# Hybrid transformer block: gated delta and top-k attention branches, FFN, layer norms

A Trainium2 kernel in Tile, and a series of changes to it. Each change is traced through the code, then its result is given.

The kernel runs one transformer block on 256 tokens of width 2048. Most weights stream from HBM through the four-slot `raw`, `hi` and `lo` tags of `wp`; each fp32 weight is split into two F32R parts and multiplied in three partial products, and some pairs of weight chunks use a seven-product scheme (`seven_pair`) on precomputed sums and forms. Small Python generators, advanced by `tick()`, interleave the branch work with these weight loops. PE and SP follow the order of the code, while the other engines are scheduled by priority. Two PSUM pools of four banks, `acc` and `aux`, hold the sums, and SBUF tiles follow one another on shared tags, where a slot passes on only after the last access to its holder.

## The inputs

The reference program's inputs, by name, type and shape:

~~~text
x: float32 [1, 256, 2048]
rel_bias: float32 [32, 8]
w_in: float32 [1, 2048, 11864]
conv_w: float32 [1, 4, 3072]
a_log: float32 [1, 8]
dt_bias: float32 [1, 8]
gdn_norm_w: float32 [1, 128]
w_branch_a: float32 [1, 1024, 2048]
w_branch_b: float32 [1, 1024, 2048]
w_out: float32 [1, 2048, 2048]
ln1_g: float32 [1, 2048]
ln1_b: float32 [1, 2048]
w_ffn_in: float32 [1, 2048, 11264]
w_ffn_out: float32 [1, 5632, 2048]
ln2_g: float32 [1, 2048]
ln2_b: float32 [1, 2048]
~~~

## The kernel

This version passes the check below. Parts that the changes do not touch are left out, as marked.

~~~python
import math
from contextlib import ExitStack
import concourse.bass as bass
import concourse.tile as tile
from concourse import mybir
from concourse._compat import with_exitstack
F32 = mybir.dt.float32
F32R = mybir.dt.float32r
U32 = mybir.dt.uint32
AF = mybir.ActivationFunctionType
OP = mybir.AluOpType
AX = mybir.AxisListType
PSUM = bass.MemoryType.PSUM
DRAM = bass.MemoryType.DRAM
P = 128
S = 256
D = 2048
KT = D // P
H = 8
NTB = S // P
D_FF = 5632
FT = D_FF // P
ALPHA = 2.0 ** 0.25
LN_EPS = 1e-5
RMS_EPS = 1e-6
HD_SCALE = 128 ** -0.5
BIG = 1e30
TAKEN = -3e38
TOPK = 64
LEAD = 70
LN1_AHEAD = ((20, 20, 20), (38, 32, 22))
X1T_WAIT = ((5, 1, 1, 1), (6, 1, 2, 2))
INV_WAIT = 6
VT_WAIT = 6
WQ = ((3, 5, 7, 9, 10, 12, 13, 16, 17, 19), (3, 5, 7, 8, 10, 12, 13, 16))
GQ = ((2, 4, 6), (2, 4, 6), (0, 2, 4, 6), (2, 4, 6))
GO = (range(8), range(8), (1, 3, 2, 4, 5, 6, 0, 7), range(8))
ZQ = (2, 4, 6)
ZO = (0, 1, 3, 2, 4, 5, 6, 7)
OQ = (2, 4, 6)
WALL = sorted({*WQ[0], *WQ[1]})
FQ = ((4, 6), *[(2, 4, 6)] * 9)
OUT_AT = (8, 9, 10)
LN2_LOAD = (5, 7, 9, 11)
FETCH = (6, 8, 11, 14, 15, 18)
HELD = 4
N_WARM = 9
C_ID, C_TRI, C_ONE, C_M1, C_M2, C_M3, C_LV, C_SH = 0, 128, 256, 384, 512, 640, 768, 960
C_N = 1088
@with_exitstack
def block_kernel(ctx: ExitStack, tc: tile.TileContext, xT, x, cpack, onehot, relb, convw, alog, dtb, gnw,
                 ws, wws, win, wz, wgt, wba, wbb, woa, wob, wfi, wfg, wfo, ln1g, ln1b, ln2g, ln2b, out):
    nc = tc.nc
    cst = ctx.enter_context(tc.tile_pool(name="cst", bufs=1, side="left"))
    wp = ctx.enter_context(tc.tile_pool(name="wp", bufs=4, side="left"))
    sm = ctx.enter_context(tc.tile_pool(name="sm", bufs=1, side="left"))
    acc = ctx.enter_context(tc.tile_pool(name="acc", bufs=4, space=PSUM))
    aux = ctx.enter_context(tc.tile_pool(name="aux", bufs=4, space=PSUM))
    dr = ctx.enter_context(tc.tile_pool(name="dr", bufs=1, space=DRAM))
    def ps_aux():
        return aux.tile([P, 512], F32, name="aux", tag="aux")
    def ps_acc():
        return acc.tile([P, 512], F32, name="acc", tag="acc")
    ident = cst.tile([P, P], F32, name="ident")
    ctx.enter_context(tc.manual_schedule(engines={mybir.EngineType.PE, mybir.EngineType.SP}))
    def chunk(src, pool=None, lead=LEAD):
        n = src.shape[1]
        pool = pool or wp
        with tc.high_priority(offset=lead):
            raw = wp.tile([P, n], F32, name="raw", tag="raw")
            nc.sync.dma_start(raw, src)
            hi = pool.tile([P, n], F32R, name="hi", tag="hi")
            nc.scalar.copy(hi, raw)
            lo = pool.tile([P, n], F32R, name="lo", tag="lo")
# ... lines 75 to 78 left out
    clock = [0]
    def start(gen, at_once=False):
        chains.append([gen, clock[0] + (next(gen) if at_once else 0)])
    def tick():
        clock[0] += 1
        for ch in list(chains):
            wait = ch[1]
            if isinstance(wait, str):
                if wait not in done or done[wait] >= clock[0]:
                    continue
            elif wait > clock[0]:
                continue
            try:
                n = next(ch[0])
            except StopIteration:
                chains.remove(ch)
                continue
            ch[1] = n if isinstance(n, str) else clock[0] + n
    def event(name):
        done[name] = clock[0]
    def finish():
        while chains:
            tick()
# ... lines 102 to 116 left out
    def group_ws(srcs):
        pss = [ps_acc(), ps_acc()]
        for ci, src in enumerate(srcs):
# ... lines 120 to 122 left out
            for kk in range(4):
                k = 4 * ci + kk
                cs = [slice(c * P, (c + 1) * P) for c in range(2)]
                for c in range(2):
                    nc.tensor.matmul(pss[c], hv[:, kk, cs[c]], X2[k // 4][:, k % 4], start=(k == 0), stop=False,
                                     skip_group_check=True)
                for c in range(2):
                    nc.tensor.matmul(pss[c][:, :S], lv[:, kk, cs[c]], xh[:, k, :], start=False, stop=(k == KT - 1),
                                     skip_group_check=True)
            tick()
        return pss
    def join(dst, ps):
        t = p1.tile([P, S], F32, name="half2", tag="half2", bufs=2)
        nc.scalar.copy(t, ps[:, S:])
        nc.vector.tensor_add(dst, ps[:, :S], t)
    def xs_mm(ps, hi, lo, ci, n, lh, ll, tb):
        hv = hi.rearrange("p (k c) -> p k c", k=2)
        lv = lo.rearrange("p (k c) -> p k c", k=2)
        for kk in range(2):
            k = 2 * ci + kk
            xh = lh[:, k, tb * P:(tb + 1) * P]
            xl = ll[:, k, tb * P:(tb + 1) * P]
            nc.tensor.matmul(ps, xh, hv[:, kk], start=(k == 0), stop=False)
            nc.tensor.matmul(ps, xh, lv[:, kk], start=False, stop=False)
            nc.tensor.matmul(ps, xl, hv[:, kk], start=False, stop=(k == 2 * n - 1))
    def block_xs(srcs, lh, ll, ps=ps_acc):
        pss = [ps(), ps()]
        for ci, src in enumerate(srcs):
            hi, lo = chunk(src)
            for tb in range(NTB):
                xs_mm(pss[tb], hi, lo, ci, len(srcs), lh, ll, tb)
            tick()
        return pss
# ... lines 156 to 172 left out
    def split(hi, lo, src):
        nc.scalar.copy(hi, src)
        nc.vector.tensor_sub(lo, src, hi.bitcast(F32))
    def bc(ap, shape):
        return ap.to_broadcast(shape)
    def mm3(o, sh, sl, hi, lo, first, last):
        nc.tensor.matmul(o, sh, hi, start=first, stop=False)
        nc.tensor.matmul(o, sh, lo, start=False, stop=False)
        nc.tensor.matmul(o, sl, hi, start=False, stop=last)
    def pair_chunks(src, q, pool=None):
        return [chunk(src[2 * q + j], pool) for j in range(2)]
    def plain(bank, cks, sh, sl, q, j, n, tb, last, first=False):
        k = 2 * q + (j + n) % 2
        ts = slice(tb * P, tb * P + P)
        hi, lo = cks[j]
        cs = slice(n * 512, (n + 1) * 512)
        mm3(bank[2 * tb + n], sh[:, k, ts], sl[:, k, ts], hi[:, cs], lo[:, cs], first and j == 0, last and j == 1)
    def plain_pair(bank, src, sh, sl, q, first, last):
        cks = pair_chunks(src, q)
        for j in range(2):
            for n in range(2):
                for tb in range(NTB):
                    plain(bank, cks, sh, sl, q, j, n, tb, last, first)
            tick()
    def hl_parts(v, hi, lo):
        nc.scalar.copy(hi, v)
        nc.vector.tensor_sub(lo, v, hi.bitcast(F32))
        return [(hi[:, i:i + 512], lo[:, i:i + 512]) for i in range(0, v.shape[1], 512)]
    def sum13(t, ra, rb):
        nc.vector.tensor_tensor(t.rearrange("p (a n) -> p a n", a=2), ra.rearrange("p (a n) -> p a n", a=2),
                                bc(rb[:, None, 512:], [P, 2, 512]), op=OP.add)
    def sum24(t, t13, ra, rb):
        nc.vector.tensor_add(t[:, :512], t13[:, :512], ra[:, 512:])
        nc.vector.tensor_add(t[:, 512:], t[:, :512], rb[:, :512])
    def early_sums(src, q, home, ready):
        ra, rb = home("wraw"), home("wraw")
        nc.sync.dma_start(ra, src[2 * q])
        nc.sync.dma_start(rb, src[2 * q + 1])
        yield 2
        t13, t24 = home("wt"), home("wt")
        sum13(t13, ra, rb)
        yield 1
        sum24(t24, t13, ra, rb)
        yield 1
        t1, t3 = hl_parts(t13, home("thi"), home("tlo"))
        yield 1
        t2, t4 = hl_parts(t24, home("thi"), home("tlo"))
        ready[q] = t1, t2, t3, t4
    def seven_pair(bank, wbank, src, sh, sl, q, form, home, first, last, ready={}):
# ... lines 222 to 227 left out
        else:
            with tc.high_priority(offset=LEAD):
                ra = home("wraw")
                nc.sync.dma_start(ra, src[2 * q])
                rb = wp.tile([P, 1024], F32, name="raw", tag="raw")
                nc.sync.dma_start(rb, src[2 * q + 1])
                form = form(q)
                def chunk_parts(v):
                    n = v.shape[1]
                    return hl_parts(v, *(wp.tile([P, n], F32R, name=t, tag=t) for t in ("hi", "lo")))
# ... lines 238 to 251 left out
        mm3(wbank[3], *form(0), *t1, first, last)
        mm3(wbank[2], *form(2), *t3, first, last)
        mm3(wbank[1], *form(1), *t2, first, last)
        mm3(bank[2], sh[:, kb, t1s], sl[:, kb, t1s], *t4, False, False)
        tick()
    def forms(g, a1, a2, b1, b2):
        nc.vector.tensor_sub(g[0], a2, b2)
        nc.vector.tensor_sub(g[1], a1, g[0])
        nc.vector.tensor_sub(g[2], a2, a1)
        nc.vector.tensor_sub(g[3], b1, g[1])
    padp = ctx.enter_context(tc.tile_pool(name="padp", bufs=1, side="right"))
    pad = padp.tile([P, 24], F32, name="pad")
    nc.vector.memset(pad, 0.0)
    pads = sm.tile([P, 16], F32, name="pads")
    nc.vector.memset(pads, 0.0)
    xs_ = ExitStack()
    xpool = xs_.enter_context(tc.tile_pool(name="xp", bufs=1, side="right"))
    X2 = [xpool.tile([P, KT // 4, 2, S], F32R, name=f"X2_{i}") for i in range(4)]
    XH = [t[:, :, 0] for t in X2]
    XL = [t[:, :, 1] for t in X2]
    class KV:
        def __init__(self, tiles):
            self.t = tiles
        def __getitem__(self, idx):
            p, k, r = idx
            return self.t[k // 4][p, k % 4, r]
    xh, xl = KV(XH), KV(XL)
    rp = ctx.enter_context(tc.tile_pool(name="rp", bufs=1, side="left", reuse_waits="tile"))
    ph1 = ExitStack()
    p1 = ph1.enter_context(tc.tile_pool(name="p1", bufs=1, side="left"))
    def T(name, shape, dtype=F32, tag=None):
        return p1.tile(shape, dtype, name=name, tag=tag or name)
    s_kT, s_qT = (rp.tile([P, H, S], F32, name=n, tag=f"x1_{tb}") for tb, n in enumerate(("s_kT", "s_qT")))
    s_vT = T("s_vT", [P, H, S])
    s_rv = T("s_rv", [P, NTB, H, P])
    s_mn = T("s_mn", [P, NTB, H, P])
    s_u = T("s_u", [P, NTB * H, P])
    s_t = T("s_t", [P, NTB * H, P])
    s_in = T("s_in", [P, NTB, H, P])
    s_bm = T("s_bm", [P, H, S])
    s_e = T("s_e", [P, 2, H, P])
    s_ak = T("s_ak", [P, 1024])
    s_sq = T("s_sq", [P, 1024])
    first_ = [T(n, [P, H * S], F32R, tag=t) for n, t in (("wsh", "oh_"), ("wsl", "ol_"))]
    mnv = s_mn.rearrange("p a h d -> p (a h) d")
    kbv = s_t.rearrange("p (h t) d -> p h (t d)", h=H)
    cp = T("cp", [P, C_N - P])
    alog_t = T("alog", [P, H])
    dtb_t = T("dtb", [P, H])
    cw = T("cw", [P, 24, 4])
    gnw_t = T("gnw", [P, 1])
    oneh = s_e.rearrange("p a h d -> p (a h d)")
    def C(o, n=P, p=P):
        return cp[:p, o - P:o - P + n]
    def t16(name):
        return T(name, [P, NTB, H])
    bidx = [0]
    def w_in_block():
        b = bidx[0]
        bidx[0] += 1
        return [win[b, i] for i in range(8)]
    gidx = [0]
    def groups(chain, ev, *args):
        for c in (0, 2):
            b = gidx[0]
            gidx[0] += 1
            start(chain(c, group_ws([wws[b, k] for k in range(4)]), ev if c else None, *args))
    def join_chain(c, pss, ev, dst, free=None):
        if free:
            yield free
        for i, ps in enumerate(pss):
            join(dst[:, c + i], ps)
        if ev:
            event(ev)
    def need(*names):
        for n in names:
            assert n in done, n
    xraw = [s_vT, s_rv.rearrange("p a h d -> p (a h) d").rearrange("p (k two) d -> p k (two d)", two=2)]
    wsr = s_mn.rearrange("p a h d -> p (a h d)")
    wsh, wsl = first_
    warm = sm.tile([P, 1], F32, name="warm")
    nc.vector.memset(warm, 0.0)
    nc.scalar.copy(warm, warm)
    nc.vector.memset(s_bm[:, 0], 0.0)
    a = ps_aux()
    for _ in range(N_WARM):
        nc.tensor.matmul(a[:, :P], s_bm[:, 0, :P], s_bm[:, 0, P:], start=True, stop=True)
    pk = ps_aux()
    pss = [ps_acc(), ps_acc()]
    srcs = w_in_block()
# ... lines 342 to 367 left out
    d_tab = dr.tile([16, H, 384], F32, name="d_tab")
# ... lines 369 to 372 left out
    nc.gpsimd.memset(half, -0.5)
    def rsqrt(dst, src, n):
        nc.gpsimd.tensor_tensor(dst, src, n, op=OP.pow)
    def taps(y, src, c):
        nc.scalar.activation(y, src, AF.Copy, scale=cw[:, c, 3:4])
        for j in (1, 2, 3):
            nc.vector.scalar_tensor_tensor(y[:, j:], src[:, :S - j], cw[:, c, 3 - j:4 - j], y[:, j:],
                                           op0=OP.mult, op1=OP.add)
    def conv_first(dst, pss):
        for i in range(4):
            taps(dst[:, i, :], pss[i // 2][:, (i % 2) * S:(i % 2 + 1) * S], 8 + i)
        nc.scalar.activation(dst[:, 0:4], dst[:, 0:4], AF.Silu)
    def conv_chain(c, pss, ev, dst, c0):
        pres = []
        for ps in pss:
            pre = p1.tile([P, S], F32, name="pre", tag="pre", bufs=2)
            join(pre, ps)
            pres.append(pre)
        yield 1
        for i, pre in enumerate(pres):
            taps(dst[:, c + i, :], pre, c0 + c + i)
        yield 1
        nc.scalar.activation(dst[:, c:c + 2], dst[:, c:c + 2], AF.Silu)
        if ev:
            event(ev)
    def v4(a):
        return a.rearrange("p (h j) -> p h j", h=4)
    def quad(fn, ps=ps_aux):
        a = ps()
        for i in range(4):
            fn(a[:, i * P:(i + 1) * P], i)
        return a
# ... lines 405 to 475 left out
    d_m = dr.tile([4, NTB * H, 32, 32], F32, name="d_m")
    d_x = dr.tile([4, NTB * H, 32, 32], F32, name="d_x")
# ... lines 478 to 533 left out
                def gram(o, i):
                    kk = s_kT[:, hh * 4 + i, tb * P:(tb + 1) * P]
                    nc.tensor.matmul(o, kk, kk, start=True, stop=True)
# ... lines 537 to 611 left out
    def heads4(fn):
        for hh in range(2):
            a = quad(lambda o, i: fn(o, hh * 4 + i))
            yield v4(a), slice(hh * 4, hh * 4 + 4)
    def mm1(o, l, r):
        nc.tensor.matmul(o, l, r, start=True, stop=True)
# ... lines 618 to 665 left out
    def index_chain():
        yield "qi"
        yield 1
        for tb in range(NTB):
# ... lines 670 to 672 left out
            for g0 in range(0, H, 2 * nh):
# ... lines 674 to 679 left out
                for odd in range(2):
                    rel = p1.tile([P, 512], F32, name="rel", tag="rel", bufs=2)
# ... lines 682 to 713 left out
    def attend_chain():
# ... lines 715 to 718 left out
        for tb in range(NTB):
            ns = P * (tb + 1)
            nh = 512 // ns
            L = lg[tb]
# ... lines 723 to 744 left out
        for a, hs in heads4(lambda o, h: nc.tensor.transpose(o, lg[0][:, h, :], ident)):
            nc.scalar.copy(pt0[:, hs], a)
        yield 1
        for q in range(4):
            a = quad(lambda o, i: nc.tensor.transpose(o, lg[1][:, q * 2 + i // 2, (i % 2) * P:(i % 2 + 1) * P], ident))
            dst = pt1[:, q * 4:q * 4 + 4].rearrange("p h d -> p (h d)")
            if q % 2:
                nc.vector.tensor_copy(dst, a)
            else:
                nc.scalar.copy(dst, a)
            if q == 1:
                yield 1
        yield "vb"
        yield "zready"
        out_hl.extend(T(n, [P, H, S], F32R) for n in ("oh_", "ol_"))
        oh_, ol_ = out_hl
        for tb in range(NTB):
            for hh in range(2):
                def pv(o, i):
                    h = hh * 4 + i
                    for kb in range(tb + 1):
                        nc.tensor.matmul(o, vb[:, kb, h * P:(h + 1) * P], pt0[:, h] if tb == 0 else pt1[:, h * 2 + kb],
                                         start=(kb == 0), stop=(kb == tb))
                a = quad(pv)
                hs = slice(hh * 4, hh * 4 + 4)
                split(oh_[:, hs, tb * P:(tb + 1) * P], ol_[:, hs, tb * P:(tb + 1) * P], v4(a))
            yield 1
# ... lines 772 to 799 left out
    def token_block(dst, j, *free):
        pss = block_xs(w_in_block(), xh, xl)
        need(*free)
        for tb, ps in enumerate(pss):
            nc.scalar.copy(dst[:, tb, j * 512:(j + 1) * 512], ps)
# ... lines 805 to 808 left out
    gates_home, gates_form = {}, {}
    def halves(*tiles):
        return [0, [t[:, i] for t in tiles for i in range(2)]]
    def two(name, dtype, old):
        return T(name, [P, 2, 1024], dtype, tag=old)
    def z_chain():
        yield "v1"
        yield 1
        t0 = [rp.tile([P, 2, 1024], F32R, name=f"z_t{i}", tag=f"x1_{i}") for i in range(2)]
        wt = two("z_wt", F32, "ol_")
        gates_home.update(wraw=halves(two("z_wraw", F32, "oh_")), wt=halves(wt), thi=halves(t0[0]), tlo=halves(t0[1]))
        for q, old in ((4, "s_ak"), (6, "s_sq")):
            t = T(f"g_form{q}", [P, 2, 4, P], F32R, tag=old)
            gates_form[q] = t[:, 0], t[:, 1]
        gates_form[2] = [p1.tile([P, 4, P], F32R, name="g_form2", tag="rel", bufs=2) for _ in range(2)]
        yield from early_sums(wz, ZQ[0], home, z_ready)
        yield 1
        x_form(ZQ[0], gates_form[ZQ[0]], wt[:, 0, :512], wt[:, 0, 512:])
        yield "lg"
        t1 = two("z_t2", F32R, "s_vT"), two("z_t3", F32R, "s_t")
        for tag, *t in zip(("thi", "tlo"), t0, t1):
            gates_home[tag] = halves(*t)
            gates_home[tag][0] = 2
        yield from early_sums(wz, ZQ[1], home, z_ready)
        for q in ZQ[1:]:
            yield 1
            x_form(q, gates_form[q], wt[:, 0, :512], wt[:, 0, 512:])
        event("zready")
    def raw_buffers():
        need("ob", "zready")
        for tag, old in (("wraw", "s_e"), ("wt", "s_bm")):
            gates_home[tag] = halves(two("g_" + tag, F32, old))
    def gates_buffers():
        for i, (tag, old) in enumerate((("thi", "s_in"), ("tlo", "s_u"))):
            t = rp.tile([P, 2, 1024], F32R, name="g2_" + tag, tag=f"x1_{i}")
            gates_home[tag] = halves(two("g_" + tag, F32R, old), t)
    def home(tag):
        e = gates_home[tag]
        e[0] += 1
        return e[1][(e[0] - 1) % len(e[1])]
    def late_form(q):
        t = T(f"g_form{q}", [P, 2, 4, P], F32R, tag="s_rv")
        gates_form[q] = t[:, 0], t[:, 1]
        room = gates_home["wt"][1][0]
        x_form(q, gates_form[q], room[:, :512], room[:, 512:])
    def ga_chain(src, qs):
        for q in qs:
            yield from early_sums(src, q, home, ga_ready)
        event("gaready")
    def x_form(q, dst, x32, g):
        x32 = x32.rearrange("p (k t) -> p k t", k=2)
        g = g.rearrange("p (i t) -> p i t", i=4)
        ks = slice(2 * q % 4, 2 * q % 4 + 2)
        nc.vector.tensor_add(x32, XH[q // 2][:, ks].bitcast(F32), XL[q // 2][:, ks].bitcast(F32))
        forms([g[:, j] for j in range(4)], x32[:, 0, :P], x32[:, 0, P:], x32[:, 1, :P], x32[:, 1, P:])
        split(*dst, g)
    def sums_chain(v, wbank):
        p1_, n6, n7, n5 = wbank
        nc.scalar.copy(v[0], p1_)
        nc.scalar.copy(v[2], n6)
        nc.vector.tensor_sub(v[2], v[2], p1_)
        nc.vector.tensor_add(v[1], n5, v[2])
        yield 1
        nc.vector.tensor_add(v[2], v[2], n7)
        nc.vector.tensor_add(v[3], n5, v[2])
    def x_group(src, sevens, std, shared, form_of, home, sums, at={}, order=range(KT // 2), ready={}):
        bank = [std() for _ in range(4)]
        sevens = [q for q in order if q in sevens]
        for q in order:
            if q in at:
                at[q]()
            if q in sevens:
                if q == sevens[0]:
                    wbank = [shared() for _ in range(4)]
                seven_pair(bank, wbank, src, xh, xl, q, lambda q: lambda f: [t[:, f] for t in form_of[q]], home,
                           q == sevens[0], q == sevens[-1], ready)
                if q == sevens[-1]:
                    start(sums(wbank))
            else:
                plain_pair(bank, src, xh, xl, q, q == order[0], q == order[-1])
        return bank
    def z_group():
        v = [zt[:, tb, n * 512:(n + 1) * 512] for tb in range(NTB) for n in range(2)]
        bank = x_group(wz, ZQ, ps_acc, ps_aux, gates_form, home, lambda wbank: sums_chain(v, wbank),
                       {ZQ[0]: raw_buffers}, ZO, z_ready)
        for j in range(4):
            nc.vector.tensor_tensor(v[j], bank[j], v[j], op=OP.subtract if j == 2 else OP.add)
    def gate_group(dst, i):
        c0 = i % 2 * 1024
        v = []
        def places():
            d = dst()
            v.extend(d[tb][:, c0 + n * 512:c0 + n * 512 + 512] for tb in range(NTB) for n in range(2))
            return v
        std, shared = (ps_aux, ps_acc) if i in (0, 3) else (ps_acc, ps_aux)
        at = {GO[i][2]: lambda: need("oa", "gaready")} if i == 2 else {}
        bank = x_group(wgt[i], GQ[i], std, shared, gates_form, home, lambda wbank: sums_chain(places(), wbank), at,
                       GO[i], ga_ready if i == 2 else {})
        for j in range(4):
            nc.vector.tensor_tensor(v[j], bank[j], v[j], op=OP.subtract if j == 2 else OP.add)
            nc.scalar.activation(v[j], v[j], AF.Sigmoid)
    def rows(t):
        return t.rearrange("p h t -> p (h t)")
    def transposed_split(src, j, tb):
        a = quad(lambda o, i: nc.tensor.transpose(o, src[tb][:, (j * 4 + i) * P:(j * 4 + i + 1) * P], ident))
        split(XH[j][:, :, tb * P:(tb + 1) * P], XL[j][:, :, tb * P:(tb + 1) * P], v4(a))
    def merged_chain(j):
        yield 1 if j < 3 else 2
        for tb in range(NTB):
            with tc.high_priority(offset=LEAD):
                transposed_split(ga, j, tb)
            yield 1
        if 2 * j in OQ:
            yield 1
            room = s_mn.rearrange("p a h d -> p (a h d)")
            x_form(2 * j, gates_form[2 * j], room[:, :512], room[:, 512:1024])
    g_rows = {}
    def gb_rows():
        if "b" not in g_rows:
            g_rows["b"] = [T(f"gb{tb}", [P, D], tag=t) for tb, t in enumerate(("s_vT", "s_t"))]
        return g_rows["b"]
    def ga_rows():
        if "a" not in g_rows:
            for tag in ("thi", "tlo"):
                gates_home[tag] = [0, gates_home[tag][1][:2]]
            g_rows["a"] = [rp.tile([P, D], F32, name=f"ga{tb}", tag=f"x1_{tb}") for tb in range(NTB)]
        return g_rows["a"]
    z_ready, ga_ready = {}, {}
    start(z_chain())
    token_block(vb, 0, "v1")
    token_block(vb, 1)
    event("vb")
    need("lg", "o", "mask")
    z_group()
    event("z")
    gates_buffers()
    for i in range(2):
        gate_group(gb_rows, i)
    gb = gb_rows()
    for tag in ("thi", "tlo"):
        gates_home[tag][0] = 0
    late_form(0)
    start(ga_chain(wgt[2], (2, 4)))
    for j in range(4):
        js = slice(j * 512, (j + 1) * 512)
        for tb, ps in enumerate(block_xs([wbb[j, k] for k in range(4)], *out_hl, ps_acc if j == 2 else ps_aux)):
            nc.vector.tensor_mul(gb[tb][:, js], ps, gb[tb][:, js])
    event("bb")
    for i in range(2):
        gate_group(ga_rows, 2 + i)
    ga = ga_rows()
    need("oa")
    for j in range(4):
        js = slice(j * 512, (j + 1) * 512)
        for tb, ps in enumerate(block_xs([wba[j, k] for k in range(4)], *out_hl, ps_aux if j == 3 else ps_acc)):
            gv = ga[tb][:, js]
            with tc.high_priority(offset=LEAD if j == 3 else 0):
                nc.vector.tensor_mul(gv, ps, gv)
                nc.vector.tensor_add(gv, gv, gb[tb][:, js])
        start(merged_chain(j))
    x1 = [None, None]
    stats = {}
    def out_block(tb, g, n):
        j = 2 * g + n
        return x1[tb][:, j * 512:(j + 1) * 512]
    def seven_chain(g, wbank, m):
        p1_, n6, n7, n5 = wbank
        v11, v12, v21, v22 = (out_block(tb, g, n) for tb in range(NTB) for n in range(2))
        def scaled(v, other, op=OP.add):
            nc.vector.scalar_tensor_tensor(v, v, ALPHA, other, op0=OP.mult, op1=op)
        nc.scalar.copy(m, n6)
        scaled(v11, p1_)
        nc.vector.tensor_sub(m, m, p1_)
        yield 1
        scaled(v12, n5)
        scaled(v22, n5)
        yield 1
        nc.vector.tensor_add(v12, v12, m)
        nc.vector.tensor_add(m, m, n7)
        yield 1
        scaled(v21, m, OP.subtract)
        nc.vector.tensor_add(v22, v22, m)
    def add_out(tb, g, n, ps):
        v = out_block(tb, g, n)
        nc.vector.tensor_add(v, v, ps)
        if 2 * g + n == 0:
            stats[tb] = sm.tile([P, 4, 6], F32, name="stats", tag="stats", bufs=2)
        nc.vector.bn_stats(stats[tb][:, 2 * g + n, :], v)
    def load_x():
        for tb in range(NTB):
            x1[tb] = rp.tile([P, D], F32, name=f"x1_{tb}", tag=f"x1_{tb}")
            nc.gpsimd.dma_start(x1[tb], x[:, tb, :])
    bank = x_group(woa, OQ, ps_acc, ps_aux, gates_form, home,
                   lambda wbank: seven_chain(0, wbank, mnv.rearrange("p t d -> p (t d)")[:, 1024:1536]), {2: load_x})
    finish()
    for tb in range(NTB):
        for n in range(2):
            add_out(tb, 0, n, bank[2 * tb + n])
    ph1.close()
    d_x1 = dr.tile([NTB, P, D], F32, name="d_x1")
    fh = ExitStack()
    hp_ = fh.enter_context(tc.tile_pool(name="hp", bufs=1, side="left", reuse_waits="tile"))
    hH, hL = [None] * (FT // 4), [None] * (FT // 4)
    def h_tile(pool, i):
        hH[i], hL[i] = (pool.tile([P, 4, S], F32R, name=f"{hl}{i}", tag=f"{hl}{i}") for hl in ("hH", "hL"))
    d_h = dr.tile([FT // 4, 2, P, 1024], F32, name="d_h")
    def passing():
        return [hp_.tile([P, 4, S], F32R, name="pass", tag=f"{hl}0") for hl in ("hH", "hL")]
    def put_out(i, hl):
        for j, t in enumerate(hl):
            nc.gpsimd.dma_start(d_h[i, j], t.rearrange("p k t -> p (k t)").bitcast(F32))
    def fetch(i, j):
        t = (hH, hL)[j][i]
        nc.sync.dma_start(t.rearrange("p k t -> p (k t)").bitcast(F32), d_h[i, j])
# ... lines 1023 to 1026 left out
    gp = l1.enter_context(tc.tile_pool(name="gp1", bufs=1, side="left", reuse_waits="tile"))
    ex = l1.enter_context(tc.tile_pool(name="ex1", bufs=4, side="left", reuse_waits="tile"))
    hv = sm.tile([P, 1], F32, name="hv")
    nc.gpsimd.memset(hv, -0.5)
    def ln_load(pool, gsrc, bsrc):
        gt = pool.tile([P, D], F32, name="lng")
        bt = pool.tile([P, D], F32, name="lnb")
        nc.gpsimd.dma_start(gt, bass.AP(tensor=gsrc.tensor, offset=gsrc.offset, ap=[[0, P], [1, D]]))
        nc.gpsimd.dma_start(bt, bass.AP(tensor=bsrc.tensor, offset=bsrc.offset, ap=[[0, P], [1, D]]))
        return gt, bt
    def add_res(tb, j, ps):
        v = x1[tb][:, j * 512:(j + 1) * 512]
        nc.vector.scalar_tensor_tensor(v, v, ALPHA, ps, op0=OP.mult, op1=OP.add)
        nc.vector.bn_stats(stats[tb][:, j, :], v)
    def ln(tb, gt, bt, after, ahead=(0, 0, 0)):
        def first(j):
            v = x1[tb][:, j * 512:(j + 1) * 512]
            nc.vector.scalar_tensor_tensor(v, v, mv[:, 0:1], gt[:, j * 512:(j + 1) * 512],
                                           op0=OP.subtract, op1=OP.mult)
        def second(j):
            v = x1[tb][:, j * 512:(j + 1) * 512]
            nc.vector.scalar_tensor_tensor(v, v, rs, bt[:, j * 512:(j + 1) * 512], op0=OP.mult, op1=OP.add)
            after(j, v)
        with tc.high_priority(offset=ahead[0]):
            mv = sm.tile([P, 2], F32, name="mv", tag="mv", bufs=2)
            nc.vector.bn_aggr(mv, stats[tb].rearrange("p a b -> p (a b)"))
            ve = sm.tile([P, 1], F32, name="ve", tag="ve", bufs=2)
            nc.vector.tensor_scalar(ve, mv[:, 1:2], LN_EPS, None, op0=OP.add)
            rs = sm.tile([P, 1], F32, name="rs", tag="rs", bufs=2)
            rsqrt(rs, ve, hv)
            first(0)
        with tc.high_priority(offset=ahead[1]):
            second(0)
        with tc.high_priority(offset=ahead[2]):
            for j in (1, 2, 3):
                first(j)
                second(j)
    g1, b1 = ln_load(gp, ln1g, ln1b)
# ... lines 1065 to 1080 left out
    fp = xs_.enter_context(tc.tile_pool(name="fp", bufs=1, side="right", reuse_waits="tile"))
    for tag, shape, dtype, n in (("v", [P, 512], F32, 4), ("fg", [P, 2, 4, P], F32, 1),
                                 ("gs", [P, 2, 2, 4, P], F32R, 1)):
        fp.tile(shape, dtype, name=tag, tag=tag, bufs=n)
    def fv():
        return fp.tile([P, 512], F32, name="v", tag="v", bufs=4)
# ... lines 1087 to 1105 left out
    hp2 = fh.enter_context(tc.tile_pool(name="hp2", bufs=1, side="left", reuse_waits="tile"))
# ... lines 1107 to 1109 left out
    for tag, dtype, i in (("wraw", F32, 7), ("wt", F32, 8), ("thi", F32R, 9), ("tlo", F32R, 10)):
        f_home[tag] = [0, [hp2.tile([P, 1024], dtype, name=f"f_{tag}", tag=f"{hl}{i}") for hl in ("hH", "hL")]]
    def fhome(tag):
        e = f_home[tag]
        e[0] += 1
        return e[1][e[0] % 2]
    f_form = {}
    def f_forms_chain():
# ... lines 1118 to 1121 left out
        t = [rp.tile([P, 2, 2, 4, P], F32R, name="f_form", tag=f"x1_{tb}") for tb in range(NTB)]
# ... lines 1123 to 1129 left out
    d_g = dr.tile([len(WALL), P, 1024], F32, name="d_g")
    def hidden_chain(i, bank, v, std):
# ... lines 1132 to 1156 left out
        if ps:
            def pv(t, j):
                t = t.rearrange("p (q two t) -> p q two t", two=2, t=P)
                return t[:, slice(ps[0] % 2, ps[-1] % 2 + 1), j]
            n = len(ps)
            g = fp.tile([P, 2, 4, P], F32, name="fg", tag="fg", bufs=1)[:, :n]
            gi = [g[:, :, j] for j in range(4)]
            forms(gi, pv(hq[0], 0), pv(hq[1], 0), pv(hq[0], 1), pv(hq[1], 1))
            gs = fp.tile([P, 2, 2, 4, P], F32R, name="gs", tag="gs", bufs=1)[:, :n]
# ... lines 1166 to 1168 left out
    NG = FT // 4 - 1
# ... lines 1170 to 1172 left out
        def places():
            sums.extend(fv() for _ in range(4))
            return sums
# ... lines 1176 to 1181 left out
    def wq_tile(tag):
        return wq.tile([P, 1024], F32 if tag in ("wt", "wraw") else F32R, name=tag, tag=tag,
                       bufs=2 if tag in ("wt", "wraw") else 3)
    def streamed(q):
        gt = wq_tile("gt")
        nc.sync.dma_start(gt.bitcast(F32), d_g[WALL.index(q)])
        gt = gt.rearrange("p (a b t) -> p a b t", a=2, b=4)
        return lambda i: (gt[:, 0, i], gt[:, 1, i])
    wqs = ExitStack()
    def group(g, ps_std, ps_w, n):
        nonlocal wq, mp_
        bank = [ps_std() for _ in range(4)]
        for q in range(n):
            if not g and q == 2:
                finish()
                for i in OUT_AT:
                    h_tile(hp2, i)
                for tb in range(NTB):
                    x1[tb] = rp.tile([P, D], F32, name=f"x1_{tb}", tag=f"x1_{tb}")
                xs_.close()
                mp_ = fh.enter_context(tc.tile_pool(name="mp", bufs=1, side="right", reuse_waits="tile"))
                wq = wqs.enter_context(tc.tile_pool(name="wq", bufs=2, side="left", reuse_waits="tile"))
                for tag in ("tlo", "thi", "wt", "gt", "wraw"):
                    wq_tile(tag)
            if q == WQ[g][0]:
                wbank = [ps_w() for _ in range(4)]
            if g and q in LN2_LOAD:
                ln2_load(LN2_LOAD.index(q))
            if not g and q in FETCH:
                fetch(OUT_AT[0] + FETCH.index(q) // 2, FETCH.index(q) % 2)
            if not g and 15 <= q < 19:
                c, tb = divmod(q - 15, 2)
                cs = slice(c * 1024, c * 1024 + 1024)
                nc.sync.dma_start(x1[tb][:, cs], d_x1[tb, :, cs])
            if q in WQ[g]:
                seven_pair(bank, wbank, wfo[g], hh_, hl_, q, streamed, wq_tile, q == WQ[g][0], q == WQ[g][-1])
                if q == WQ[g][-1]:
                    start(seven_chain(g, wbank, mp_.tile([P, 512], F32, name="wm", tag="wm")))
            else:
                plain_pair(bank, wfo[g], hh_, hl_, q, q == 0, q == FT // 2 - 1)
        return bank
    ln2_t = []
    def ln2_load(i):
        src = (ln2g, ln2b)[i // 2]
        ln2_t.append(hp_.tile([P, 1024], F32, name=f"ln2_{i}", tag=("hH0", "hL0", "hH1", "hL1")[i]))
        nc.gpsimd.dma_start(ln2_t[i], bass.AP(tensor=src.tensor, offset=src.offset + i % 2 * 1024, ap=[[0, P], [1, 1024]]))
    bank = group(0, ps_aux, ps_acc, FT // 2)
    assert not chains
    for tb in range(NTB):
        for n in range(2):
            add_out(tb, 0, n, bank[2 * tb + n])
    bank = group(1, ps_acc, ps_aux, FT // 2 - HELD)
    wqs.close()
    ex2 = fh.enter_context(tc.tile_pool(name="ex2", bufs=4, side="left", reuse_waits="tile"))
    held = []
    for q in range(FT // 2 - HELD, FT // 2):
        cks = pair_chunks(wfo[1], q, ex2 if q < FT // 2 - HELD // 2 else None)
        for j in range(2):
            for n in range(2):
                plain(bank, cks, hh_, hl_, q, j, n, 0, q == FT // 2 - 1)
            tick()
        held.append((q, cks))
    finish()
    class Halves:
        def __init__(self, *tiles):
            self.t = tiles
        def __getitem__(self, idx):
            i = idx[1].start
            return self.t[i // 1024][:, i % 1024:i % 1024 + 512]
    def ln2(tb):
        ln(tb, Halves(*ln2_t[:2]), Halves(*ln2_t[2:]), lambda j, v: (nc.sync if j % 2 else nc.scalar).dma_start(
            out[tb * P:(tb + 1) * P, j * 512:(j + 1) * 512], v))
    for n in range(2):
        add_out(0, 1, n, bank[n])
    ln2(0)
    for n in range(2):
        for q, cks in held:
            for j in range(2):
                plain(bank, cks, hh_, hl_, q, j, n, 1, q == FT // 2 - 1)
        add_out(1, 1, n, bank[2 + n])
    ln2(1)
    assert not chains
    fh.close()
def _consts():
    import numpy as np
    p = np.arange(P)
    c = np.zeros((P, C_N), np.float32)
    c[:, C_ID:C_ID + P] = np.eye(P)
    c[:, C_TRI:C_TRI + P] = p[:, None] <= p[None, :]
    c[:, C_ONE:C_ONE + P] = 1.0
    c[:, C_M1:C_M1 + P] = np.where(p[None, :] < p[:, None], 0.0, -BIG)
    c[:, C_M2:C_M2 + P] = np.where(p[None, :] >= p[:, None], 0.0, -BIG)
    c[:, C_M3:C_M3 + P] = np.where(p[None, :] <= p[:, None], 0.0, -BIG)
    for lv in range(3):
        b = 16 << lv
        n = 64 // b
        col = (np.arange(n)[:, None] * 2 * b + np.zeros((1, b), int)).reshape(-1)
        c[:, C_LV + 64 * lv:C_LV + 64 * (lv + 1)] = (p[:, None] // b * b) == col[None, :]
    c[:64, C_SH:C_SH + 64] = np.eye(64)
    c[:64, C_SH + 64:C_SH + 128] = np.eye(64)
    dist = np.maximum(255 - np.arange(384), 0)
    ratio = np.log(np.maximum(dist, 1).astype(np.float32) / np.float32(16)) / np.float32(math.log(8.0))
    large = np.minimum(16 + (ratio * np.float32(16)).astype(np.int32), 31)
    bucket = np.where(dist < 16, dist, large)
    oh = (np.arange(32)[:, None] == bucket[None, :]).astype(np.float32)
    return c, oh
def _arrays(i):
    import numpy as np
    def ca(a):
        return np.ascontiguousarray(a)
    x = np.asarray(i["x"])[0]
    w = np.asarray(i["w_in"])[0]
    def tiled(m, kt, ncol=512):
        k, n = m.shape
        return ca(m.reshape(k // (kt * P), kt, P, n // ncol, ncol).transpose(3, 0, 2, 1, 4)
                  .reshape(n // ncol, k // (kt * P), P, kt * ncol))
    def paired(m):
        kt, ng = m.shape[0] // P, m.shape[1] // 1024
        v = m.reshape(kt // 2, 2, P, ng, 2, 512)
        c = [np.stack([v[:, j, :, :, 0], v[:, 1 - j, :, :, 1]], axis=3) for j in range(2)]
        v = np.stack(c, axis=1)
        return ca(v.transpose(3, 0, 1, 2, 4, 5).reshape(ng, kt, P, 1024))
    o = dict(qkv=0, a=3072, b=3080, z=3088, qb=4112, kb=5136, vb=6160, qi=7184, ki=7696, wi=7760, ga=7768, gb=9816)
    small = np.concatenate([w[:, o["ki"]:o["ki"] + 64], w[:, o["wi"]:o["wi"] + 8], w[:, o["a"]:o["a"] + 8],
                            w[:, o["b"]:o["b"] + 8], np.zeros((D, 40), w.dtype)], axis=1)
    seq = [(1024, 1024), (0, 1024), (2048, 1024), (o["qi"], 512), (o["qb"], 1024), (o["kb"], 1024),
           (o["vb"], 1024), (o["z"], 1024)]
    wi = np.concatenate([w[:, s:s + n] for s, n in seq], axis=1)
    fm = slice(512, 1024 * 5 + 512)
    tm = np.concatenate([wi[:, :512], wi[:, fm.stop:]], axis=1)
    wf = np.asarray(i["w_ffn_in"])[0]
    wf0 = ca(wf.reshape(D, 2, FT, P)[:, :, :4].transpose(0, 2, 1, 3).reshape(D, 1024))
    wf1 = ca(wf.reshape(D, 2, FT // 4, 512)[:, :, 1:].transpose(0, 2, 1, 3).reshape(D, 2 * D_FF - 1024))
    c, oh = _consts()
    cw = np.asarray(i["conv_w"])[0]
    return {
        "xT": ca(x.T.reshape(KT, P, S).transpose(1, 0, 2)),
        "x": ca(x.reshape(NTB, P, D).transpose(1, 0, 2)),
        "cpack": c,
        "onehot": oh,
        "relb": ca(np.asarray(i["rel_bias"])),
        "convw": ca(cw.T.reshape(24, P, 4).transpose(1, 0, 2)),
        "alog": ca(np.broadcast_to(np.asarray(i["a_log"]), (P, H))),
        "dtb": ca(np.broadcast_to(np.asarray(i["dt_bias"]), (P, H))),
        "gnw": ca(np.asarray(i["gdn_norm_w"]).reshape(P, 1)),
        "ws": tiled(small, 4, P)[0],
        "wws": tiled(wi[:, fm], 4, 256),
        "win": tiled(tm[:, :1536], 2),
        "wz": paired(tm[:, 1536:])[0],
        "wgt": paired(np.concatenate([w[:, o["gb"]:o["gb"] + 2048], w[:, o["ga"]:o["ga"] + 2048]], axis=1)),
        "wba": tiled(np.asarray(i["w_branch_a"])[0], 2),
        "wbb": tiled(np.asarray(i["w_branch_b"])[0], 2),
        "woa": paired(np.asarray(i["w_out"])[0][:, :1024])[0],
        "wob": tiled(np.asarray(i["w_out"])[0][:, 1024:], 2),
        "wfi": tiled(wf0, 2),
        "wfg": paired(wf1),
        "wfo": paired(np.asarray(i["w_ffn_out"])[0].reshape(FT // 4, 512, D)[[*range(3, FT // 4), 1, 2, 0]].reshape(D_FF, D)),
        "ln1g": ca(np.asarray(i["ln1_g"])[0]),
        "ln1b": ca(np.asarray(i["ln1_b"])[0]),
        "ln2g": ca(np.asarray(i["ln2_g"])[0]),
        "ln2b": ca(np.asarray(i["ln2_b"])[0]),
    }
def kernel(**inputs):
    import numpy as _np
    import concourse.bacc as _bacc
    import concourse.tile as _tile
    from concourse.bass_utils import run_bass_kernel_spmd as _run
    nc = _bacc.Bacc("TRN2", target_bir_lowering=False, num_devices=1)
    arrays, args = {}, []
    for name, a in _arrays(inputs).items():
        arrays[f"in_{name}_dram"] = a
        args.append(nc.dram_tensor(f"in_{name}_dram", a.shape, mybir.dt.from_np(a.dtype), kind="ExternalInput").ap())
    args.append(nc.dram_tensor("out_0_dram", (S, D), F32, kind="ExternalOutput").ap())
    with _tile.TileContext(nc) as tc:
        block_kernel(tc, *args)
    r = _run(nc, [arrays], core_ids=[0])
    return r.results[0]["out_0_dram"].reshape(1, S, D)
~~~

## The check

Each version is built for the chip and then run in the instruction-level simulator with its race detector on. The run must end, and the outputs must be finite and agree with the reference within bounds. A version can fail by a data race (a PSUM bank conflict among them), a semaphore race, a deadlock, NaN or inf, wrong values, a read of memory that it has not written, or a refusal by the build. The simulator fills memory that was never written with NaN and refuses most reads of bytes that still belong to an earlier tile. Tile gives a tile its slot at its first write; tiles of one tag take their slots in the order in which the code first writes them, while other ready work may be reordered; a deadlock over slots is found when the kernel is built.

## Change 1, to the kernel above

~~~diff
--- before.py
+++ after.py
@@ -303,6 +303,7 @@
     oneh = s_e.rearrange("p a h d -> p (a h d)")
     def C(o, n=P, p=P):
         return cp[:p, o - P:o - P + n]
+    T("even", [P, 8])
     def t16(name):
         return T(name, [P, NTB, H])
     bidx = [0]
@@ -864,13 +865,15 @@
         split(*dst, g)
     def sums_chain(v, wbank):
         p1_, n6, n7, n5 = wbank
-        nc.scalar.copy(v[0], p1_)
-        nc.scalar.copy(v[2], n6)
-        nc.vector.tensor_sub(v[2], v[2], p1_)
-        nc.vector.tensor_add(v[1], n5, v[2])
-        yield 1
-        nc.vector.tensor_add(v[2], v[2], n7)
-        nc.vector.tensor_add(v[3], n5, v[2])
+        with tc.high_priority(offset=LEAD):
+            nc.scalar.copy(v[0], p1_)
+            nc.scalar.copy(v[2], n6)
+            nc.vector.tensor_sub(v[2], v[2], p1_)
+            nc.vector.tensor_add(v[1], n5, v[2])
+        yield 1
+        with tc.high_priority(offset=LEAD):
+            nc.vector.tensor_add(v[2], v[2], n7)
+            nc.vector.tensor_add(v[3], n5, v[2])
     def x_group(src, sevens, std, shared, form_of, home, sums, at={}, order=range(KT // 2), ready={}):
         bank = [std() for _ in range(4)]
         sevens = [q for q in order if q in sevens]
~~~

The change declares a small p1 tile, `even`, that nothing uses, and wraps both halves of `sums_chain` in `tc.high_priority(offset=LEAD)`. Two things are to be checked: whether the raised copies and adds still follow the `wbank` matmuls and the release of the slots that `v` takes over, and whether p1 accepts `even` without a write and keeps every other tile sound.

`start` only appends the generator, so `tick` runs `sums_chain` after `seven_pair` has issued its `wbank` matmuls. `tc.high_priority` changes a priority and removes no dependency: `nc.scalar.copy(v[0], p1_)` still reads a bank that PE writes. Each `with` block closes before or opens after `yield 1`, so no other chain inherits the raise.

In the gate groups these copies make the first writes to the tiles behind `v`. `gb0` and `gb1` use tags `s_vT` and `s_t`, whose holders `z_t2` and `z_t3` left `gates_home` in `gates_buffers`. `ga_rows` cuts the lists to `[:2]` before its tiles take `x1_0` and `x1_1`. The old tiles' last matmuls therefore stand earlier in PE's manual order, and the raised copies wait only for work that does not wait for them.

`T("even", [P, 8])` has a tag of its own and costs 8 × 4 = 32 bytes per partition. It has no write, so it never takes a slot, and no line reads it, so no NaN is met. Every other tile keeps its tag, shape and succession.

Verdict: it passes the check.

Result: the version passed the check.

## Change 2, to the kernel above

~~~diff
--- before.py
+++ after.py
@@ -755,7 +755,7 @@
             if q == 1:
                 yield 1
         yield "vb"
-        yield "zready"
+        yield 1
         out_hl.extend(T(n, [P, H, S], F32R) for n in ("oh_", "ol_"))
         oh_, ol_ = out_hl
         for tb in range(NTB):
@@ -890,7 +890,7 @@
     def z_group():
         v = [zt[:, tb, n * 512:(n + 1) * 512] for tb in range(NTB) for n in range(2)]
         bank = x_group(wz, ZQ, ps_acc, ps_aux, gates_form, home, lambda wbank: sums_chain(v, wbank),
-                       {ZQ[0]: raw_buffers}, ZO, z_ready)
+                       {ZQ[0]: lambda: need("ob", "zready")}, ZO, z_ready)
         for j in range(4):
             nc.vector.tensor_tensor(v[j], bank[j], v[j], op=OP.subtract if j == 2 else OP.add)
     def gate_group(dst, i):
~~~

The change lets `attend_chain` go on one tick after `vb` rather than at `zready`, and replaces `raw_buffers` in `z_group` with a bare `need`. Two things are to be checked: whether `z_chain` has finished with `z_wraw` and `z_wt` before `out_hl` takes tags `oh_` and `ol_`, and whether every later `home("wraw")` and `home("wt")` returns a tile that still owns its slot.

`z_wraw` sits on tag `oh_` and `z_wt` on `ol_`, one slot each. `z_chain` makes its last accesses before `event("zready")`. A slot passes on only after every access to its holder, so the first `split` into `out_hl` waits for them wherever it is written, and they read nothing from `out_hl`. `z_chain` itself is no obstacle.

`gates_home["wraw"]` is set only in `z_chain` and `raw_buffers`, and the latter is no longer called. Every later `home("wraw")` returns a half of `z_wraw`, and `ga_chain` loads into these halves after two gate groups. `z_wraw` keeps its slot at least that long.

The four `quad(pv)` results, two token blocks by two head halves, hold all four `aux` slots until `split` writes `oh_`, which waits for `z_wraw`. `wbank` opens in `z_group` at q = 2, behind them in PE's order, and finds no `aux` slot. PE stops, the four `hi` slots stay full, then the four `raw` slots, and SP stops ahead of the loads that end `z_wraw`. The circle is closed.

Verdict: it deadlocks.

Result: the version deadlocked.

~~~text
DeadlockException: Deadlock detected!
Tile oh__3713 (needed by I-3720, InstTensorCopy from kernel.py::174) is waiting for a slot of tag 'oh_' (without tag= or offset=, a tile's tag is its name) of pool 'p1' (bufs=1); all of that tag's slots are held by z_wraw_3300.
Tile aux_3806 (needed by I-3822, InstMatmult from kernel.py::179) is waiting for a slot of tag 'aux' (without tag= or offset=, a tile's tag is its name) of pool 'aux' (bufs=4); all of that tag's slots are held by aux_3715, aux_3722, aux_3748, aux_3759.
Tile hi_3878 (needed by I-3879, InstTensorCopy from kernel.py::73) is waiting for a slot of tag 'hi' (without tag= or offset=, a tile's tag is its name) of pool 'wp' (bufs=4); all of that tag's slots are held by hi_3812, hi_3818, hi_3845, hi_3851.
[cut]
~~~

## Change 3, to the kernel above

~~~diff
--- before.py
+++ after.py
@@ -890,7 +890,7 @@
     def z_group():
         v = [zt[:, tb, n * 512:(n + 1) * 512] for tb in range(NTB) for n in range(2)]
         bank = x_group(wz, ZQ, ps_acc, ps_aux, gates_form, home, lambda wbank: sums_chain(v, wbank),
-                       {ZQ[0]: raw_buffers}, ZO, z_ready)
+                       {ZQ[0]: lambda: need("ob", "zready")}, ZO, z_ready)
         for j in range(4):
             nc.vector.tensor_tensor(v[j], bank[j], v[j], op=OP.subtract if j == 2 else OP.add)
     def gate_group(dst, i):
~~~

The change replaces `raw_buffers` in `z_group` with a `need` on the same two events, so `gates_home` keeps its earlier `wraw` and `wt` entries. Two things are to be checked: whether `z_wraw` and `z_wt` still own their bytes at each `home` call after `out_hl` takes tags `oh_` and `ol_`, and whether `out_hl` can get those slots before the matmuls that read it.

`z_chain` fills `gates_home` with halves of `z_wraw` (tag `oh_`) and `z_wt` (tag `ol_`). Only `raw_buffers` replaces those entries, and nothing calls it now. `home` goes on returning these halves: `ra = home("wraw")` in `seven_pair` takes them during the gate groups, and `early_sums` takes both for each pair in `ga_chain`. A tile's release depends on all its accessors, so both tiles own their bytes at every such call.

That ownership decides the second place. Each tag has one slot, so the `split` that first writes `out_hl` waits for the last `home` access to `z_wraw`, in code after `z_group`. Until that `split`, the four `quad(pv)` results hold all four `aux` slots. `z_group` opens `wbank` in `aux` at q = 2, and its first `mm3` gets no bank. PE, in manual order, stops there. Chunks behind it fill the four `hi` slots and then the four `raw` slots, so SP never reaches the later loads into `z_wraw`, and its slot is never freed. `z_wt` blocks `ol_` likewise, but `split` writes `oh_` first.

Verdict: it deadlocks.

Result: the version deadlocked.

~~~text
DeadlockException: Deadlock detected!
Tile oh__3732 (needed by I-3739, InstTensorCopy from kernel.py::174) is waiting for a slot of tag 'oh_' (without tag= or offset=, a tile's tag is its name) of pool 'p1' (bufs=1); all of that tag's slots are held by z_wraw_3300.
Tile aux_3806 (needed by I-3822, InstMatmult from kernel.py::179) is waiting for a slot of tag 'aux' (without tag= or offset=, a tile's tag is its name) of pool 'aux' (bufs=4); all of that tag's slots are held by aux_3734, aux_3741, aux_3772, aux_3783.
Tile hi_3878 (needed by I-3879, InstTensorCopy from kernel.py::73) is waiting for a slot of tag 'hi' (without tag= or offset=, a tile's tag is its name) of pool 'wp' (bufs=4); all of that tag's slots are held by hi_3812, hi_3818, hi_3845, hi_3851.
[cut]
~~~

## Change 4, on top of change 1

~~~diff
--- before.py
+++ after.py
@@ -33,11 +33,12 @@
 INV_WAIT = 6
 VT_WAIT = 6
 WQ = ((3, 5, 7, 9, 10, 12, 13, 16, 17, 19), (3, 5, 7, 8, 10, 12, 13, 16))
-GQ = ((2, 4, 6), (2, 4, 6), (0, 2, 4, 6), (2, 4, 6))
-GO = (range(8), range(8), (1, 3, 2, 4, 5, 6, 0, 7), range(8))
+GQ = ((2, 4, 6), (0, 2, 4, 6), (0, 2, 4, 6), (0, 2, 4, 6))
+GO = (range(8), (1, 0, 3, 2, 5, 4, 6, 7), (1, 3, 2, 4, 5, 6, 0, 7), (1, 0, 3, 2, 5, 4, 6, 7))
+OO = (1, 3, 0, 2, 5, 4, 6, 7)
 ZQ = (2, 4, 6)
 ZO = (0, 1, 3, 2, 4, 5, 6, 7)
-OQ = (2, 4, 6)
+OQ = (0, 2, 4, 6)
 WALL = sorted({*WQ[0], *WQ[1]})
 FQ = ((4, 6), *[(2, 4, 6)] * 9)
 OUT_AT = (8, 9, 10)
@@ -132,7 +133,7 @@
             tick()
         return pss
     def join(dst, ps):
-        t = p1.tile([P, S], F32, name="half2", tag="half2", bufs=2)
+        t = pieces(1)
         nc.scalar.copy(t, ps[:, S:])
         nc.vector.tensor_add(dst, ps[:, :S], t)
     def xs_mm(ps, hi, lo, ci, n, lh, ll, tb):
@@ -292,6 +293,12 @@
     s_e = T("s_e", [P, 2, H, P])
     s_ak = T("s_ak", [P, 1024])
     s_sq = T("s_sq", [P, 1024])
+    s_pc = T("s_pc", [P, 1024])
+    T("s_x", [P, 2048])
+    turns = [0, 0]
+    def pieces(i):
+        turns[i] += 1
+        return s_pc[:, (2 * i + turns[i] % 2) * S:(2 * i + turns[i] % 2 + 1) * S]
     first_ = [T(n, [P, H * S], F32R, tag=t) for n, t in (("wsh", "oh_"), ("wsl", "ol_"))]
     mnv = s_mn.rearrange("p a h d -> p (a h) d")
     kbv = s_t.rearrange("p (h t) d -> p h (t d)", h=H)
@@ -386,7 +393,7 @@
     def conv_chain(c, pss, ev, dst, c0):
         pres = []
         for ps in pss:
-            pre = p1.tile([P, S], F32, name="pre", tag="pre", bufs=2)
+            pre = pieces(0)
             join(pre, ps)
             pres.append(pre)
         yield 1
@@ -848,14 +855,19 @@
         e[0] += 1
         return e[1][(e[0] - 1) % len(e[1])]
     def late_form(q):
-        t = T(f"g_form{q}", [P, 2, 4, P], F32R, tag="s_rv")
+        t = T(f"g_form{q}", [P, 2, 4, P], F32R, tag="s_pc")
         gates_form[q] = t[:, 0], t[:, 1]
-        room = gates_home["wt"][1][0]
+        yield 3
+        room = T("f_room", [P, 1024], tag="s_x")
         x_form(q, gates_form[q], room[:, :512], room[:, 512:])
-    def ga_chain(src, qs):
+    def early_chain(src, qs, ready, ev):
         for q in qs:
-            yield from early_sums(src, q, home, ga_ready)
-        event("gaready")
+            yield from early_sums(src, q, home, ready)
+        event(ev)
+    def next_sets(*olds):
+        for tag, old in zip(("thi", "tlo"), olds):
+            e = gates_home[tag]
+            gates_home[tag] = [0, e[1][:2] + halves(two("h_" + old, F32R, old))[1]]
     def x_form(q, dst, x32, g):
         x32 = x32.rearrange("p (k t) -> p k t", k=2)
         g = g.rearrange("p (i t) -> p i t", i=4)
@@ -923,7 +935,7 @@
             yield 1
         if 2 * j in OQ:
             yield 1
-            room = s_mn.rearrange("p a h d -> p (a h d)")
+            room = wo_room
             x_form(2 * j, gates_form[2 * j], room[:, :512], room[:, 512:1024])
     g_rows = {}
     def gb_rows():
@@ -932,11 +944,10 @@
         return g_rows["b"]
     def ga_rows():
         if "a" not in g_rows:
-            for tag in ("thi", "tlo"):
-                gates_home[tag] = [0, gates_home[tag][1][:2]]
+            next_sets("s_x", "s_mn")
             g_rows["a"] = [rp.tile([P, D], F32, name=f"ga{tb}", tag=f"x1_{tb}") for tb in range(NTB)]
         return g_rows["a"]
-    z_ready, ga_ready = {}, {}
+    z_ready, ga_ready, wo_ready = {}, {}, {}
     start(z_chain())
     token_block(vb, 0, "v1")
     token_block(vb, 1)
@@ -945,13 +956,13 @@
     z_group()
     event("z")
     gates_buffers()
+    start(late_form(0))
     for i in range(2):
         gate_group(gb_rows, i)
     gb = gb_rows()
     for tag in ("thi", "tlo"):
         gates_home[tag][0] = 0
-    late_form(0)
-    start(ga_chain(wgt[2], (2, 4)))
+    start(early_chain(wgt[2], (2, 4), ga_ready, "gaready"))
     for j in range(4):
         js = slice(j * 512, (j + 1) * 512)
         for tb, ps in enumerate(block_xs([wbb[j, k] for k in range(4)], *out_hl, ps_acc if j == 2 else ps_aux)):
@@ -960,6 +971,9 @@
     for i in range(2):
         gate_group(ga_rows, 2 + i)
     ga = ga_rows()
+    next_sets("s_x", "s_rv")
+    wo_room = T("wo_room", [P, 2048], tag="s_mn")
+    start(early_chain(woa, (2, 4), wo_ready, "woready"))
     need("oa")
     for j in range(4):
         js = slice(j * 512, (j + 1) * 512)
@@ -1002,7 +1016,7 @@
             x1[tb] = rp.tile([P, D], F32, name=f"x1_{tb}", tag=f"x1_{tb}")
             nc.gpsimd.dma_start(x1[tb], x[:, tb, :])
     bank = x_group(woa, OQ, ps_acc, ps_aux, gates_form, home,
-                   lambda wbank: seven_chain(0, wbank, mnv.rearrange("p t d -> p (t d)")[:, 1024:1536]), {2: load_x})
+                   lambda wbank: seven_chain(0, wbank, wo_room[:, 1024:1536]), {0: load_x}, OO, wo_ready)
     finish()
     for tb in range(NTB):
         for n in range(2):
@@ -1349,7 +1363,7 @@
     import concourse.bacc as _bacc
     import concourse.tile as _tile
     from concourse.bass_utils import run_bass_kernel_spmd as _run
-    nc = _bacc.Bacc("TRN2", target_bir_lowering=False, num_devices=1)
+    nc = _bacc.Bacc("TRN2", target_bir_lowering=False, num_devices=1, dynamic_dma_scratch_size=8192)
     arrays, args = {}, []
     for name, a in _arrays(inputs).items():
         arrays[f"in_{name}_dram"] = a
~~~

The change moves more pairs to `seven_pair`, reorders groups, prepares `woa` sums early, rehomes scratch in `s_pc` and `s_x`, and sets the DMA scratch to 8192. Two things are to be checked: whether the `thi` and `tlo` halves behind `wo_ready` stay unwritten until their matmuls in `OO` order, and whether each new tile on `s_x`, `s_mn`, `s_rv` and `s_pc` follows its predecessor's last access.

`next_sets("s_x", "s_rv")` sets the counters to 0 and gives `thi` and `tlo` four halves each. `early_chain(woa, (2, 4), wo_ready, "woready")` takes two of each per pair: halves 0 and 1 hold `wo_ready[2]`, halves 2 and 3 hold `wo_ready[4]`, and the counters stand at 4.

`OO` is (1, 3, 0, 2, 5, 4, 6, 7) and `OQ` contains 0, so pair 0 is the first seven pair. It has no entry in `wo_ready` and forms its own sums, drawing `thi` and `tlo` from `home` as gate groups without early sums do. 4 % 4 = 0 gives it half 0, then half 1. Its sums overwrite those of pair 2, whose matmuls come next. The accesses are ordered, so nothing races: pair 2 multiplies its forms by pair 0's sums.

The rehomed tiles are in order: each tag has one slot, the first tile on `s_x` is never written, and `merged_chain` and `seven_chain` now name `wo_room`. The wrong products reach the first 1024 columns of `x1`, and the layer norm spreads them over the row.

Verdict: it gives wrong values.

Result: the version gave wrong values.

~~~text
output 0 (1, 256, 2048): relative error 4.664e-01 (under 2e-2 is asked for); farthest at (0, 76, 684): 50.27146530151367 for -11.527874946594238
~~~
